# Early load of the first query/key weights, one PSUM bank per group for the first projection, and later splitting of the first value weights

A Trainium2 kernel in raw Bass, reviewed for correctness before it was run.

## The reference

~~~python
import jax, jax.numpy as jnp
from jax import lax
import numpy as np
D_MODEL = 1024
BATCH = 1
SEQ = 1024
DEPTH = 1
CHUNK = 64
EPS = 1e-6
A_HEADS = 8
A_WIDTH = D_MODEL // 2
A_HEAD_DIM = A_WIDTH // A_HEADS
A_LEFT_CHUNKS = 8
A_BAND = (A_LEFT_CHUNKS + 1) * CHUNK
REL_CLIP = 2 * CHUNK
B_HEADS = 4
B_V_WIDTH = D_MODEL // 2
B_QK_WIDTH = B_V_WIDTH // 2
B_KEY_DIM = B_QK_WIDTH // B_HEADS
B_VAL_DIM = B_V_WIDTH // B_HEADS
B_GATE_RANK = 16
B_GATE_TEMP = 16.0
N_BRANCH = 2
IN_SPLIT = (A_WIDTH, A_WIDTH, A_WIDTH,
            B_QK_WIDTH, B_QK_WIDTH, B_V_WIDTH,
            B_V_WIDTH, B_GATE_RANK,
            N_BRANCH * D_MODEL)
IN_COLS = sum(IN_SPLIT)
SPLIT_POINTS = tuple(sum(IN_SPLIT[:i + 1]) for i in range(len(IN_SPLIT) - 1))
N_GROUPS = 4
EXPERTS_PER_GROUP = 8
N_EXPERTS = N_GROUPS * EXPERTS_PER_GROUP
TOP_K = 2
D_EXPERT = D_MODEL // 4
kernel_name = "hybrid_chunkattn_gla_hiermoe"
def rms_norm(x, gain):
    xf = x.astype(jnp.float32)
    y = xf * lax.rsqrt(jnp.mean(xf * xf, axis=-1, keepdims=True) + EPS)
    return (y * gain.astype(jnp.float32)).astype(x.dtype)
def chunk_band_attention(q, k, v, q_gain, k_gain, rel_bias):
    b_, s_, h_, dh = q.shape
    nc = s_ // CHUNK
    pad = A_LEFT_CHUNKS * CHUNK
    q = rms_norm(q, q_gain) * (dh ** -0.5)
    k = rms_norm(k, k_gain)
    k_pad = jnp.pad(k, ((0, 0), (pad, 0), (0, 0), (0, 0)))
    v_pad = jnp.pad(v, ((0, 0), (pad, 0), (0, 0), (0, 0)))
    q_pos = jnp.arange(CHUNK)[:, None] + pad
    k_pos = jnp.arange(A_BAND)[None, :]
    rel = jnp.clip(q_pos - k_pos, -REL_CLIP, REL_CLIP) + REL_CLIP
    bias = jnp.transpose(rel_bias[rel], (2, 0, 1)).astype(jnp.float32)
    q_chunks = jnp.transpose(q.reshape(b_, nc, CHUNK, h_, dh), (1, 0, 2, 3, 4))
    def one_chunk(args):
        c, q_c = args
        start = c * CHUNK
        k_band = lax.dynamic_slice_in_dim(k_pad, start, A_BAND, axis=1)
        v_band = lax.dynamic_slice_in_dim(v_pad, start, A_BAND, axis=1)
        s = jnp.einsum('bqhd,bkhd->bhqk', q_c, k_band).astype(jnp.float32) + bias
        valid = (start + jnp.arange(A_BAND)) >= pad
        s = jnp.where(valid[None, None, None, :], s, -jnp.inf)
        p = jax.nn.softmax(s, axis=-1).astype(v.dtype)
        return jnp.einsum('bhqk,bkhd->bqhd', p, v_band)
    out = lax.map(one_chunk, (jnp.arange(nc), q_chunks))
    return jnp.transpose(out, (1, 0, 2, 3, 4)).reshape(b_, s_, h_ * dh)
def gla_chunked(q, k, v, log_a):
    b_, s_, h_, dk = q.shape
    dv = v.shape[-1]
    nc = s_ // CHUNK
    out_dtype = v.dtype
    def to_chunks(t):
        t = t.astype(jnp.float32).reshape(b_, nc, CHUNK, h_, t.shape[-1])
        return jnp.transpose(t, (1, 0, 3, 2, 4))
    qc = to_chunks(q) * (dk ** -0.5)
    kc, vc, gc = to_chunks(k), to_chunks(v), to_chunks(log_a)
    causal = jnp.tril(jnp.ones((CHUNK, CHUNK), dtype=bool))
    def step(state, inp):
        q_c, k_c, v_c, g_c = inp
        b = jnp.cumsum(g_c, axis=2)
        o_inter = jnp.einsum('bhck,bhkv->bhcv', q_c * jnp.exp(b), state)
        diff = b[:, :, :, None, :] - b[:, :, None, :, :]
        decay = jnp.exp(jnp.where(causal[:, :, None], diff, -jnp.inf))
        attn = jnp.einsum('bhik,bhjk,bhijk->bhij', q_c, k_c, decay)
        o_intra = jnp.einsum('bhij,bhjv->bhiv', attn, v_c)
        b_last = b[:, :, -1:, :]
        new_state = (jnp.exp(b_last[:, :, 0, :])[..., None] * state
                     + jnp.einsum('bhck,bhcv->bhkv', k_c * jnp.exp(b_last - b), v_c))
        return new_state, o_inter + o_intra
    state0 = jnp.zeros((b_, h_, dk, dv), jnp.float32)
    _, o = lax.scan(step, state0, (qc, kc, vc, gc))
    o = jnp.transpose(o, (1, 0, 3, 2, 4)).reshape(b_, s_, h_, dv)
    return o.astype(out_dtype)
def hier_moe(h, w_group, b_group, w_router, b_router, w_gate, w_up, w_down):
    shape = h.shape
    hf = h.reshape(-1, shape[-1])
    t_ = hf.shape[0]
    g_prob = jax.nn.softmax((hf @ w_group).astype(jnp.float32) + b_group, axis=-1)
    g_top, g_idx = lax.top_k(g_prob, 1)
    e_logits = ((hf @ w_router).astype(jnp.float32) + b_router).reshape(t_, N_GROUPS, EXPERTS_PER_GROUP)
    e_in_group = jnp.take_along_axis(e_logits, g_idx[:, :, None], axis=1)[:, 0]
    e_top, e_idx = lax.top_k(e_in_group, TOP_K)
    e_w = jax.nn.softmax(e_top, axis=-1) * g_top
    expert_id = g_idx * EXPERTS_PER_GROUP + e_idx
    gates = jnp.sum(jax.nn.one_hot(expert_id, N_EXPERTS, dtype=jnp.float32) * e_w[..., None], axis=1)
    gates = gates.astype(h.dtype)
    y = jnp.zeros_like(hf)
    for e in range(N_EXPERTS):
        a = jax.nn.silu(hf @ w_gate[e]) * (hf @ w_up[e])
        y = y + gates[:, e:e + 1] * (a @ w_down[e])
    return y.reshape(shape)
def setup_inputs(seed: int = 0) -> dict:
    key = jax.random.key(seed)
    ks = jax.random.split(key, 20)
    f32 = jnp.float32
    def nrm(k, shape, scale):
        return jax.random.normal(k, shape, f32) * scale
    return {
        "x": nrm(ks[0], (BATCH, SEQ, D_MODEL), 1.0),
        "norm_mix_gain": 1.0 + nrm(ks[1], (DEPTH, D_MODEL), 0.02),
        "w_in": nrm(ks[2], (DEPTH, D_MODEL, IN_COLS), D_MODEL ** -0.5),
        "a_q_gain": 1.0 + nrm(ks[3], (DEPTH, A_HEADS, A_HEAD_DIM), 0.02),
        "a_k_gain": 1.0 + nrm(ks[4], (DEPTH, A_HEADS, A_HEAD_DIM), 0.02),
        "rel_bias": nrm(ks[5], (2 * REL_CLIP + 1, A_HEADS), 0.2),
        "b_gate_up": nrm(ks[6], (DEPTH, B_GATE_RANK, B_QK_WIDTH), B_GATE_RANK ** -0.5),
        "b_gate_bias": nrm(ks[7], (DEPTH, B_QK_WIDTH), 0.1),
        "b_out_gain": 1.0 + nrm(ks[8], (DEPTH, B_HEADS, B_VAL_DIM), 0.02),
        "proj_a": nrm(ks[9], (DEPTH, A_WIDTH, D_MODEL), A_WIDTH ** -0.5),
        "proj_b": nrm(ks[10], (DEPTH, B_V_WIDTH, D_MODEL), B_V_WIDTH ** -0.5),
        "w_out": nrm(ks[11], (DEPTH, D_MODEL, D_MODEL), D_MODEL ** -0.5),
        "norm_ffn_gain": 1.0 + nrm(ks[12], (DEPTH, D_MODEL), 0.02),
        "w_group": nrm(ks[13], (DEPTH, D_MODEL, N_GROUPS), D_MODEL ** -0.5),
        "b_group": nrm(ks[14], (DEPTH, N_GROUPS), 0.01),
        "w_router": nrm(ks[15], (DEPTH, D_MODEL, N_EXPERTS), D_MODEL ** -0.5),
        "b_router": nrm(ks[16], (DEPTH, N_EXPERTS), 0.01),
        "w_gate": nrm(ks[17], (DEPTH, N_EXPERTS, D_MODEL, D_EXPERT), D_MODEL ** -0.5),
        "w_up": nrm(ks[18], (DEPTH, N_EXPERTS, D_MODEL, D_EXPERT), D_MODEL ** -0.5),
        "w_down": nrm(ks[19], (DEPTH, N_EXPERTS, D_EXPERT, D_MODEL), D_EXPERT ** -0.5),
    }
def reference(x, norm_mix_gain, w_in, a_q_gain, a_k_gain, rel_bias, b_gate_up, b_gate_bias,
              b_out_gain, proj_a, proj_b, w_out, norm_ffn_gain, w_group, b_group, w_router,
              b_router, w_gate, w_up, w_down):
    b_, s_, _ = x.shape
    for l in range(DEPTH):
        h = rms_norm(x, norm_mix_gain[l])
        u = h @ w_in[l]
        a_q, a_k, a_v, b_q, b_k, b_v, b_r, b_lr, gate_cols = jnp.split(u, SPLIT_POINTS, axis=-1)
        y_a = chunk_band_attention(a_q.reshape(b_, s_, A_HEADS, A_HEAD_DIM),
                                   a_k.reshape(b_, s_, A_HEADS, A_HEAD_DIM),
                                   a_v.reshape(b_, s_, A_HEADS, A_HEAD_DIM),
                                   a_q_gain[l], a_k_gain[l], rel_bias)
        log_a = jax.nn.log_sigmoid((b_lr @ b_gate_up[l]).astype(jnp.float32)
                                   + b_gate_bias[l].astype(jnp.float32)) / B_GATE_TEMP
        o_b = gla_chunked(b_q.reshape(b_, s_, B_HEADS, B_KEY_DIM),
                          b_k.reshape(b_, s_, B_HEADS, B_KEY_DIM),
                          b_v.reshape(b_, s_, B_HEADS, B_VAL_DIM),
                          log_a.reshape(b_, s_, B_HEADS, B_KEY_DIM))
        y_b = rms_norm(o_b, b_out_gain[l]).reshape(b_, s_, B_V_WIDTH) * jax.nn.silu(b_r)
        g_a, g_b = jnp.split(jax.nn.sigmoid(gate_cols), N_BRANCH, axis=-1)
        merged = g_a * (y_a @ proj_a[l]) + g_b * (y_b @ proj_b[l])
        x = x + merged @ w_out[l]
        h = rms_norm(x, norm_ffn_gain[l])
        x = x + hier_moe(h, w_group[l], b_group[l], w_router[l], b_router[l],
                         w_gate[l], w_up[l], w_down[l])
    return x
_drawn_inputs = setup_inputs
def setup_inputs(seed=0):
    import zlib
    import numpy as np
    out = dict(_drawn_inputs(seed))
    spreads = {}
    factors = {'a_q_gain': 8.0,
     'a_k_gain': 7.702,
     'rel_bias': 3.043,
     'b_out_gain': 3.476,
     'b_group': 11.924,
     'b_router': 3.285}
    for name, (base, spread) in spreads.items():
        noise = np.random.default_rng([zlib.crc32(name.encode()), seed]).standard_normal(out[name].shape)
        drawn = base * np.exp(spread * noise) if base else spread * noise
        out[name] = __import__('jax').numpy.asarray(drawn.astype(out[name].dtype))
    for name, factor in factors.items():
        out[name] = (out[name] * factor).astype(out[name].dtype)
    return out
~~~

## The kernel before

This version passed the check below.

Parts that the change does not touch are left out, as marked.

~~~python
from contextlib import ExitStack
import concourse.bass as bass
from concourse import mybir
ALU = mybir.AluOpType
ACT = mybir.ActivationFunctionType
AX = mybir.AxisListType
F32 = mybir.dt.float32
F32R = mybir.dt.float32r
I32 = mybir.dt.int32
U32 = mybir.dt.uint32
P = 128
D = 1024
SEQ = 1024
T = SEQ // P
KD = D // P
EPS = 1e-6
CHUNK = 64
LEFT = 8
HALF = 512
A_W, A_H, A_D = 512, 8, 64
A_PAIRS = A_H // 2
BAND_T = LEFT * CHUNK // P + 1
BANDW = BAND_T * P
B_V, B_QK, B_H, B_DK, B_DV, RANK = 512, 256, 4, 64, 128, 16
B_PAIRS = B_H // 2
GATE_TEMP = 16.0
LEVELS = 8
NG, EPG, NE = 4, 8, 32
DE = 256
MAX_OVER = 2 * SEQ // P
TILES = NE + MAX_OVER
NEG = -1e30
# ... lines 33 to 39 left out
def layer_kernel(nc, x, g1, wv, wqk, wlr, wd, wout, qg, kg, bog, gup, gbias, relx, g2p, wr, br,
# ... lines 41 to 48 left out
    with ExitStack() as top:
        def sem(name):
            return top.enter_context(nc.semaphore(name))
        def sb(name, shape, dt=F32, ctx=top):
            return ctx.enter_context(nc.sbuf_tensor(name, shape, dt))
        ps = top.enter_context(nc.psum_tensor("ps", [P, 8, HALF], F32))
# ... lines 55 to 58 left out
        ones = sb("ones", [P, P])
        head_mean = sb("head_mean", [P, P])
        tri16 = sb("tri16", [P, P])
        before = sb("before", [P, P])
# ... lines 63 to 66 left out
        bog_sb = sb("bog_sb", [P, B_H])
        lgt = sb("lgt", [P, T, NG + NE])
        eps_sb = sb("eps_sb", [P, 1])
        c_pool = sem("c_pool")
        c_dve = sem("c_dve")
        yaT = sb("yaT", [P, A_W // P, SEQ])
        ybT = sb("ybT", [P, B_V // P, SEQ])
        hT = sb("hT", [P, KD, SEQ])
        mid = ExitStack()
        va = sb("va", [P, T, A_W], ctx=mid)
        vb = sb("vb", [P, T, B_V], ctx=mid)
        rs = sb("rs", [P, T, B_V], ctx=mid)
        with ExitStack() as st:
            wraw = [a[:].rearrange("p a (b c) -> p (a b) c", c=HALF) for a in (yaT, ybT)]
            wvH = [sb(f"wvH{u}", [P, KD, HALF], F32R, ctx=st) for u in range(2)]
            wvL = [sb(f"wvL{u}", [P, KD, HALF], F32R, ctx=st) for u in range(2)]
            hsH = [sb(f"hsH{u}", [P, KD, P], F32R, ctx=st) for u in range(2)]
            hsL = [sb(f"hsL{u}", [P, KD, P], F32R, ctx=st) for u in range(2)]
            xin = [rs[:, 2 * u:2 * u + 2, :].rearrange("p a b -> p (a b)") for u in range(2)]
            hn = [rs[:, 4 + 2 * u:6 + 2 * u, :].rearrange("p a b -> p (a b)") for u in range(2)]
            msq = sb("msq", [P, 2], ctx=st)
            rstd = sb("rstd", [P, 2], ctx=st)
            sg = [sb(f"sg{u}", [P, HALF], ctx=st) for u in range(2)]
            x_in = [sem(f"x_in{u}") for u in range(2)]
            wraw_in = [sem(f"wraw_in{n}") for n in range(4)]
            msq_ready = sem("msq_ready")
            rms_ready = sem("rms_ready")
# ... lines 94 to 99 left out
            wvH_ready = sem("wvH_ready")
            wvL_ready = sem("wvL_ready")
            v_psum = sem("v_psum")
            v_taken = sem("v_taken")
# ... lines 104 to 111 left out
            with nc.Block() as block:
                @block.sync
                def _(sp):
# ... lines 115 to 119 left out
                    for n in range(2):
                        ks = slice(n * KD // 2, (n + 1) * KD // 2)
                        sp.dma_start(wraw[0][:, ks, :], wv[:, ks, 0:HALF]).then_inc(wraw_in[n], 16)
                    for t in range(2, 4):
                        sp.wait_ge(hn_ready, t - 1)
                        sp.dma_start(xin[t % 2], x_t[t]).then_inc(x_in[t % 2], 16)
                    sp.dma_start(wraw[1][:], wv[:, :, HALF:2 * HALF]).then_inc(wraw_in[2], 16)
                    with sp.Fori(2, T // 2) as i:
                        for u in range(2):
                            sp.wait_ge(hn_ready, i * 2 + u - 1)
                            sp.dma_start(xin[u], x_t[i * 2 + u]).then_inc(x_in[u], 16)
                    sp.wait_ge(wvL_ready, KD)
                    sp.dma_start(wraw[0][:], wv[:, :, 2 * HALF:3 * HALF]).then_inc(wraw_in[3], 16)
                @block.scalar
                def _(act):
                    act.wait_ge(c_pool, 10)
                    def mean_square(t, u, n):
                        act.wait_ge(x_in[u], n * 16)
                        nc.scalar.activation(hn[u], xin[u], ACT.Square, scale=D ** -0.5,
                                             accum_out=msq[:, u:u + 1]).then_inc(msq_ready, 1)
                        act.wait_ge(msq_ready, t + 1)
                        nc.scalar.activation(msq[:, u:u + 1], msq[:, u:u + 1], ACT.Sqrt,
                                             bias=eps_sb[:]).then_inc(rms_ready, 1)
                    def load_of(t, u):
                        return (t - u) // 2 + 1
                    def high_weights(g, k):
                        nc.scalar.copy(wvH[g % 2][:, bass.ds(k, 1), :],
                                       wraw[g % 2][:, bass.ds(k, 1), :]).then_inc(wvH_ready, 1)
                    def take(g, t, u):
                        q = t + g * T
                        act.wait_ge(v_psum, q + 3)
                        if g < 2:
                            nc.scalar.copy((va, vb)[g][:, bass.ds(t, 1), :],
                                           ps[:, 4 + u:5 + u, :]).then_inc(v_taken, 1)
                        else:
                            act.wait_ge(v_taken, q + 1)
                            nc.scalar.activation(sg[u][:], ps[:, 4 + u, :], ACT.Sigmoid).then_inc(sg_ready, 1)
                    def step_of(g):
                        def step(t, u):
                            q = t + g * T
                            peeled = isinstance(t, int)
                            if g == 0:
                                act.wait_ge(hT_ready, t + 3)
                            act.wait_ge(v_psum, q + 1)
                            nc.scalar.copy(hsH[u][:], hT[:, :, bass.ds(t * P, P)]).then_inc(hsH_ready, 1)
                            if g == 0 and not (peeled and t == T - 1):
                                mean_square(t + 1, 1 - u, load_of(t + 1, 1 - u))
                            if peeled and t == 0:
                                if g > 0:
                                    take(g - 1, T - 1, 1)
                            else:
                                take(g, t - 1, 1 - u)
                                if g < 2:
                                    act.wait_ge(wraw_in[2 + g], 16)
                                    high_weights(g + 1, t - 1)
                                    if peeled:
                                        high_weights(g + 1, KD - 1)
                        return step
                    mean_square(0, 0, 1)
                    for k in range(KD):
                        act.wait_ge(wraw_in[k * 2 // KD], 16)
                        high_weights(0, k)
                    for g in range(3):
                        over_tiles(act, step_of(g))
                    take(2, T - 1, 1)
                @block.gpsimd
                def _(pool):
                    link = Chain(pool, c_pool)
                    link(nc.gpsimd.memset(ident[:], 0.0))
                    link(nc.gpsimd.affine_select(out=ident[:], in_=ident[:], compare_op=ALU.not_equal, fill=1.0,
                                                 base=0, pattern=[[-1, P]], channel_multiplier=1))
                    link(nc.gpsimd.memset(ones[:], 1.0))
                    link(nc.gpsimd.memset(eps_sb[:], EPS))
                    link(nc.gpsimd.memset(head_mean[:], 0.0))
                    for h in range(2):
                        link(nc.gpsimd.memset(head_mean[h * A_D:(h + 1) * A_D, h * A_D:(h + 1) * A_D], 1.0 / A_D))
                    link(nc.gpsimd.memset(tri16[:], 1.0 / GATE_TEMP))
                    link(nc.gpsimd.affine_select(out=tri16[:], in_=tri16[:], compare_op=ALU.is_ge, fill=0.0,
# ... lines 198 to 201 left out
                def _(dve):
                    dve.sem_inc(hT_ready, 2)
                    dve.wait_ge(load_small, 64)
                    def normalise(t, u):
# ... lines 206 to 208 left out
                        nc.vector.tensor_scalar(hn[u], xin[u], rstd[:, u:u + 1], None, ALU.mult).then_inc(hn_ready, 1)
                    def rest_of_weights(g, k):
                        dve.wait_ge(wvH_ready, k + g * KD + 1)
                        nc.vector.tensor_tensor(wvL[g % 2][:, bass.ds(k, 1), :], wraw[g % 2][:, bass.ds(k, 1), :],
                                                wvH[g % 2][:, bass.ds(k, 1), :].bitcast(F32),
                                                ALU.subtract).then_inc(wvL_ready, 1)
                    def swish(t, u):
                        dve.wait_ge(sg_ready, t + 1)
                        nc.vector.tensor_tensor(rs[:, bass.ds(t, 1), :], ps[:, 4 + u:5 + u, :],
                                                sg[u][:].unsqueeze(1), ALU.mult).then_inc(v_taken, 1)
                    def step_of(g):
                        def step(t, u):
                            peeled = isinstance(t, int)
                            tile = hT[:, :, bass.ds(t * P, P)]
                            if g == 0:
                                dve.wait_ge(hT_psum, t + 1)
                                nc.vector.tensor_tensor(tile, psT[u].rearrange("p (k c) -> p k c", k=KD),
                                                        g1_sb[:].unsqueeze(2).broadcast_to([P, KD, P]),
                                                        ALU.mult).then_inc(hT_ready, 1)
                            dve.wait_ge(hsH_ready, t + g * T + 1)
                            nc.vector.tensor_tensor(hsL[u][:], tile, hsH[u][:].bitcast(F32),
                                                    ALU.subtract).then_inc(hsL_ready, 1)
                            if g == 0 and not (peeled and t == T - 1):
                                normalise(t + 1, 1 - u)
                            if not (peeled and t == 0):
                                if g < 2:
                                    rest_of_weights(g + 1, t - 1)
                                    if peeled:
                                        rest_of_weights(g + 1, KD - 1)
                                else:
                                    swish(t - 1, 1 - u)
                        return step
                    normalise(0, 0)
                    for k in range(KD):
                        rest_of_weights(0, k)
                    for g in range(3):
                        over_tiles(dve, step_of(g))
                    swish(T - 1, 1)
                @block.tensor
                def _(pe):
                    pe.sem_inc(v_psum, 2)
                    pe.sem_inc(v_taken, 2)
                    pe.wait_ge(c_pool, 10)
                    def transposes(t, u):
                        pe.wait_ge(hn_ready, t + 1)
                        pe.wait_ge(hT_ready, t + 1)
                        for k in range(KD):
                            mm = pe.transpose(psT[u][:, k * P:(k + 1) * P], hn[u][:, k * P:(k + 1) * P], ident[:])
                        mm.then_inc(hT_psum, 1)
                    def step_of(g):
                        def step(t, u):
                            q = t + g * T
                            peeled = isinstance(t, int)
                            if g == 0 and not (peeled and t == T - 1):
                                transposes(t + 1, 1 - u)
                            pe.wait_ge(hsL_ready, q + 1)
                            pe.wait_ge(v_taken, q + 1)
                            for k in range(KD):
                                if peeled and t == 0:
                                    pe.wait_ge(wvL_ready, g * KD + k + 1)
                                for n, (h, w) in enumerate(((hsH, wvH), (hsL, wvH), (hsH, wvL))):
                                    mm = pe.matmul(ps[:, 4 + u, :], h[u][:, k, :], w[g % 2][:, k, :],
                                                   start=(k == 0 and n == 0), stop=(k == KD - 1 and n == 2))
                            mm.then_inc(v_psum, 1)
                        return step
                    transposes(0, 0)
                    for g in range(3):
                        over_tiles(pe, step_of(g))
        UN = 2 * T
        BU = 2 * UN
        ahead = ExitStack()
        w_sb = [sb(f"w_sb{u}", [P, KD, 2 * P], ctx=ahead) for u in range(2)]
        raw = sb("raw", [P, 2, 2, SEQ], ctx=ahead)
        w_in = [sem(f"w_in{u}") for u in range(2)]
        with ExitStack() as st:
            qn = [sb(f"qn{u}", [P, SEQ], ctx=st) for u in range(2)]
            kn = [sb(f"kn{u}", [P, SEQ], ctx=st) for u in range(2)]
            sq = sb("sq", [P, 2, SEQ], ctx=st)
            bias = [sb(f"bias{u}", [P, 2, BANDW], ctx=st) for u in range(2)]
            ng = [sb(f"ng{u}", [P, BANDW], ctx=st) for u in range(2)]
            pr = [sb(f"pr{u}", [P, BANDW], ctx=st) for u in range(2)]
            prT = [sb(f"prT{u}", [P, BANDW], ctx=st) for u in range(2)]
            nmax = sb("nmax", [P, 2], ctx=st)
            rsum = sb("rsum", [P, 4], ctx=st)
            rinv = sb("rinv", [P, 2], ctx=st)
            ya = [sb(f"ya{u}", [P, P], ctx=st) for u in range(2)]
            bias_in = [sem(f"bias_in{u}") for u in range(2)]
            nx_psum = sem("nx_psum")
            nx_taken = sem("nx_taken")
            raw_sq = sem("raw_sq")
            logs = sem("logs")
            roots = sem("roots")
# ... lines 301 to 314 left out
                return m // UN, t, m % 2, t + 1 - n, n
            s_ps = [ps[:, 0:2, :].rearrange("p b c -> p (b c)"), ps[:, 2:4, :].rearrange("p b c -> p (b c)")]
            tr_ps = ps[:, 4:6, :].rearrange("p b c -> p (b c)")
            yT_ps = ps[:, 5, P:2 * P]
            share = [4, 4, 3, 3, 2, 3, 3, 2]
            PROJ_U = len(share)
            mm_of = [range(KD + sum(share[:u]), KD + sum(share[:u + 1])) for u in range(PROJ_U)]
            group_end = {u: m[-1] // KD for u, m in enumerate(mm_of) if (m[-1] + 1) % KD == 0}
            ROOT_U = PROJ_U + 4
            with nc.Block() as block:
                @block.sync
                def _(sp):
                    for u in range(2):
                        sp.dma_start(w_sb[u][:], wqk[u]).then_inc(w_in[u], 16)
                    def load_bias(pair, u):
                        sp.dma_start(bias[u][0:CHUNK, :, 0:BANDW - CHUNK],
                                     relx[pair, 0:CHUNK, :, 0:BANDW - CHUNK]).then_inc(bias_in[u], 16)
                        sp.dma_start(bias[u][CHUNK:P, :, CHUNK:BANDW],
                                     relx[pair, CHUNK:P, :, CHUNK:BANDW]).then_inc(bias_in[u], 16)
                    for u in range(2):
                        load_bias(u, u)
                    for pair in range(2, A_PAIRS + 2):
                        u = pair % 2
                        sp.wait_ge(nx_psum, (pair - 2) * 8 + 4)
                        sp.dma_start(w_sb[u][:], wqk[pair]).then_inc(w_in[u], 16)
                        if pair < A_PAIRS:
                            sp.wait_ge(neg_ready, (pair - 1) * UN + 2)
                            load_bias(pair, u)
                @block.tensor
                def _(pe):
                    pe.sem_inc(probT_psum, 2)
                    pe.sem_inc(pv_psum, 2)
                    def project(par, uses, n):
                        g, k = n // KD, n % KD
                        if k == 0:
                            pe.wait_ge(nx_taken, uses + g + 1)
                        mm = pe.matmul(ps[:, 7, :], w_sb[par][:, k, (g // 2) * P:(g // 2 + 1) * P],
                                       hT[:, k, (g % 2) * HALF:(g % 2 + 1) * HALF],
                                       start=(k == 0), stop=(k == KD - 1))
                        if k == KD - 1:
                            mm.then_inc(nx_psum, 1)
                    def mean_square(uses, n0, j):
                        pe.wait_ge(raw_sq, n0 + j + 1)
                        pe.wait_ge(nx_taken, uses + 4 + j + 1)
                        pe.matmul(ps[:, 7, :], head_mean[:], sq[:, j // 2, (j % 2) * HALF:(j % 2 + 1) * HALF],
                                  start=True, stop=True).then_inc(nx_psum, 1)
                    pe.wait_ge(w_in[0], 16)
                    for n in range(4 * KD):
                        project(0, 0, n)
                    for j in range(4):
                        mean_square(0, 0, j)
                    pe.wait_ge(w_in[1], 16)
                    for n in range(KD):
                        project(1, 8, n)
                    with pe.Fori(0, A_PAIRS // 2) as i:
                        n0 = i * BU
                        for s in range(BU + 2):
                            if s < BU:
# ... lines 373 to 378 left out
                                pe.wait_ge(neg_ready, n0 + s + 1)
                                for c in range(0, nk * P, HALF):
                                    w = min(HALF, nk * P - c)
                                    mm = pe.matmul(s_ps[s % 2][:, c:c + w], qn[pp][hd, t * P:(t + 1) * P],
                                                   kn[pp][hd, k0 * P + c:k0 * P + c + w], start=True, stop=True)
# ... lines 384 to 389 left out
                                elif su == ROOT_U:
                                    pe.wait_ge(w_in[pp], i * 16 + 32)
                                    for n in range(KD):
                                        project(pp, nxt * 8 + 8, n)
                            if 0 <= s - 1 < BU:
# ... lines 395 to 401 left out
                                if m == 0:
                                    pe.wait_ge(yaT_done, i * 2 * T + 1)
                                if m >= 3 and m % 2 == 1:
                                    pe.wait_ge(ya_ready, n0 + m + 3)
                                    mm = pe.transpose(yT_ps, ya[(m - 3) // 2 % 2][:], ident[:])
# ... lines 407 to 413 left out
                                    mm = pe.matmul(ps[:, 6, h * A_D:(h + 1) * A_D], prT[m % 2][:, j * P:(j + 1) * P],
                                                   va[:, k0 + j, bass.ds((i * 2 + pp) * P + h * A_D, A_D)],
                                                   start=(j == 0), stop=(j == nk - 1))
                                mm.then_inc(pv_psum, 1)
                        pe.wait_ge(ya_ready, n0 + BU + 4)
                        pe.transpose(yT_ps, ya[1][:], ident[:]).then_inc(last_psum, 1)
                @block.scalar
                def _(act):
                    act.sem_inc(prob_ready, 2)
                    act.sem_inc(probT_ready, 1)
                    act.sem_inc(yaT_done, 1)
                    act.sem_inc(nx_taken, 1)
                    def take_projection(par, uses, g):
                        act.wait_ge(nx_psum, uses + g + 1)
                        cols = slice((g % 2) * HALF, (g % 2 + 1) * HALF)
                        nc.scalar.activation(sq[:, g // 2, cols], ps[:, 7, :], ACT.Square).then_inc(raw_sq, 1)
                        nc.scalar.copy(raw[:, par, g // 2, cols], ps[:, 7, :]).then_inc(nx_taken, 1)
                    def take_mean_square(uses, j):
                        act.wait_ge(nx_psum, uses + 4 + j + 1)
                        nc.scalar.copy(sq[:, j // 2, (j % 2) * HALF:(j % 2 + 1) * HALF],
                                       ps[:, 7, :]).then_inc(nx_taken, 1)
                    def take_roots(pair):
                        act.wait_ge(nx_taken, pair * 8 + 9)
                        nc.scalar.activation(sq[:], sq[:], ACT.Ln, bias=eps_sb[:]).then_inc(logs, 1)
                        act.wait_ge(logs, pair + 1)
                        nc.scalar.activation(sq[:], sq[:], ACT.Exp, scale=-0.5).then_inc(roots, 1)
                    def take_tile(i, tt):
                        nc.scalar.activation(yaT[:, i * 2 + tt // T, (tt % T) * P:(tt % T + 1) * P], yT_ps,
                                             ACT.Copy).then_inc(yaT_done, 1)
                    for g in range(4):
                        take_projection(0, 0, g)
                    for j in range(4):
                        take_mean_square(0, j)
                    take_roots(0)
                    act.wait_ge(norm_done, 2)
                    take_projection(1, 8, 0)
                    with act.Fori(0, A_PAIRS // 2) as i:
                        n0 = i * BU
                        for s in range(BU + 1):
                            if s < BU:
                                pp, t, h, k0, nk = unit(s)
                                w = nk * P
                                su, nxt = s % UN, i * 2 + pp + 1
                                if su - 1 in group_end:
                                    take_projection(1 - pp, nxt * 8, group_end[su - 1])
                                if su == ROOT_U + 1:
                                    act.wait_ge(norm_done, nxt * 2 + 2)
                                    take_projection(pp, nxt * 8 + 8, 0)
                                act.wait_ge(neg_ready, n0 + s + 3)
                                act.wait_ge(probT_psum, n0 + s + 1)
# ... lines 464 to 467 left out
                                if 0 <= su - PROJ_U < 4:
                                    take_mean_square(nxt * 8, su - PROJ_U)
                            if 0 <= s - 1 < BU:
                                m = s - 1
                                w = unit(m)[4] * P
                                act.wait_ge(probT_psum, n0 + m + 3)
                                if m >= 3 and m % 2 == 1:
                                    take_tile(i, (m - 3) // 2)
                                act.wait_ge(pv_psum, n0 + m + 1)
                                nc.scalar.copy(prT[m % 2][:, :w], tr_ps[:, :w]).then_inc(probT_ready, 1)
                            if s < BU and s % UN == ROOT_U - 1:
                                take_roots(i * 2 + s // UN + 1)
                        act.wait_ge(last_psum, i + 1)
# ... lines 481 to 483 left out
                def _(dve):
# ... lines 485 to 490 left out
                    for u in range(2):
                        link0(nc.vector.memset(bias[u][0:CHUNK, :, BANDW - CHUNK:BANDW], NEG))
                        link0(nc.vector.memset(bias[u][CHUNK:P, :, 0:CHUNK], NEG))
                    def norm(pair, par, b):
                        gain, dst = ((qg_sb, qn), (kg_sb, kn))[b]
                        dve.wait_ge(roots, pair + 1)
                        nc.vector.scalar_tensor_tensor(out=dst[par][:], in0=raw[:, par, b, :],
                                                       scalar=gain[:, bass.ds(pair, 1)], in1=sq[:, b, :],
                                                       op0=ALU.mult, op1=ALU.mult).then_inc(norm_done, 1)
                    norm(0, 0, 0)
                    norm(0, 0, 1)
                    with dve.Fori(0, A_PAIRS // 2) as i:
                        n0 = i * BU
                        link = Chain(dve, band_dve, i * BU)
                        for s in range(BU + 2):
# ... lines 506 to 517 left out
                            if 0 <= s - 2:
# ... lines 519 to 525 left out
                                nc.vector.tensor_scalar(ya[t % 2][:, h * A_D:(h + 1) * A_D],
                                                        ps[:, 6, h * A_D:(h + 1) * A_D], rinv[:, h:h + 1], None,
                                                        ALU.mult).then_inc(ya_ready, 1)
                            if s < BU and s % UN == ROOT_U:
                                for b in range(2):
                                    norm(i * 2 + s // UN + 1, 1 - s // UN, b)
        with ExitStack() as st:
# ... lines 533 to 548 left out
            qe = sb("qe", [P, SEQ], ctx=st)
            kdT = w_sb[0][:, 4:8, :].rearrange("p k (a c) -> p (k a) c", c=P)
            df = [sb(f"df{u}", [P, SEQ], ctx=st) for u in range(2)]
            ef = [t1, t2]
# ... lines 553 to 559 left out
            ors = sb("ors", [P, 2, 2], ctx=st)
            yb = [w_sb[0][:, u, :] for u in range(2)]
            g_consts = sem("g_consts")
            iota_ready = sem("iota_ready")
# ... lines 564 to 594 left out
            NL = LEVELS - 1
            with nc.Block() as block:
# ... lines 597 to 606 left out
                def _(pe):
                    pe.sem_inc(ybT_psum, 2)
                    pe.wait_ge(load_small, 64 + 48)
                    for half in range(2):
                        for k in range(KD):
                            mm = pe.matmul(ps[0:RANK, 6 + half, :], wlr_sb[:, k, :],
                                           hT[:, k, half * HALF:(half + 1) * HALF],
                                           start=(k == 0), stop=(k == KD - 1))
                    mm.then_inc(lr_psum, 1)
                    pe.wait_ge(w_in[1], 48)
                    def project_second(b):
                        for half in range(1 - b, 2):
                            for k in range(KD):
                                mm = pe.matmul(ps[:, 2 * b + half, :], w_sb[1][:, k, b * P:(b + 1) * P],
                                               hT[:, k, half * HALF:(half + 1) * HALF],
                                               start=(k == 0), stop=(k == KD - 1))
                        mm.then_inc(g_qk_psum, 1)
                    with pe.Fori(0, B_PAIRS) as p:
# ... lines 625 to 647 left out
                        for l in range(LEVELS):
# ... lines 649 to 651 left out
                            if l >= 2:
                                pe.wait_ge(att_part, p * LEVELS + l - 1)
                            kk, qq = (bk, bq) if l == 0 else (kl[l % 2], ql[l % 2])
                            for n in range(2 * T):
                                t, h = n % T, n // T
# ... lines 657 to 687 left out
                def _(act):
                    act.sem_inc(g_qk_ready, 1)
                    act.wait_ge(lr_psum, 1)
                    nc.scalar.copy(lrT[:], ps[0:RANK, 6:8, :].rearrange("p b c -> p (b c)")).then_inc(lr_ready, 1)
                    act.sem_inc(g_raw_ready, 1)
                    with act.Fori(0, B_PAIRS) as p:
                        act.wait_ge(g_raw_ready, p + 1)
                        act.wait_ge(yb_ready, p * T + 2)
                        rw = raw[:, bass.ds(p, 1), :, :].squeeze(1)
                        nc.scalar.activation(bq[:], rw[:, 0, :], ACT.Copy, scale=B_DK ** -0.5).then_inc(g_qk_ready, 1)
                        nc.scalar.activation(bk[:], rw[:, 1, :], ACT.Copy).then_inc(g_qk_ready, 1)
# ... lines 699 to 707 left out
                        act.wait_ge(kd_psum, p + 1)
                        nc.scalar.copy(kdT, two(4).rearrange("p (t c) -> p t c", c=P)).then_inc(kdT_ready, 1)
                        with act.If(p < 1):
                            act.wait_ge(g_qk_psum, 1)
                            nc.scalar.copy(raw[:, 1, 0, HALF:], ps[:, 1, :])
                            act.wait_ge(g_qk_psum, 2)
                            nc.scalar.copy(raw[:, 1, 1, :], two(2)).then_inc(g_raw_ready, 1)
                        for l in range(1, LEVELS):
                            act.wait_ge(diff_ready, p * NL + l)
                            nc.scalar.activation(ef[l % 2][:], df[l % 2][:], ACT.Exp).then_inc(exp_ready, 1)
                        for t in range(T):
                            act.wait_ge(o_psum, p * T + t + 1)
                            act.wait_ge(yb_ready, p * T + t + 1)
                            for h in range(2):
                                nc.scalar.activation(junk[:, h, :], ps[:, (t % 2) * 2 + h, 0:P], ACT.Square,
                                                     scale=B_DV ** -0.5,
                                                     accum_out=oms[:, t % 2, h:h + 1]).then_inc(oms_ready, 1)
# ... lines 725 to 728 left out
                def _(dve):
# ... lines 730 to 750 left out
                    with dve.Fori(0, B_PAIRS) as p:
# ... lines 752 to 798 left out
                        for t in range(T + 1):
                            if t < T:
                                dve.wait_ge(u_psum, p * T + t + 1)
                                for h in range(2):
                                    hd = slice(h * B_DK, (h + 1) * B_DK)
                                    u = ps[hd, 4 + t % 2, h * P:(h + 1) * P]
                                    if t == 0:
                                        ins = nc.vector.tensor_copy(state[0][hd, :], u)
                                    else:
                                        ins = nc.vector.scalar_tensor_tensor(
                                            out=state[t % 2][hd, :], in0=state[(t - 1) % 2][hd, :],
# ... lines 810 to 838 left out
        with ExitStack() as st:
            GATES = 2 * KD * P
            PA, PB = GATES, GATES + (A_W // P) * P
            WD = PB + (B_V // P) * P
# ... lines 843 to 859 left out
            with nc.Block() as block:
# ... lines 861 to 902 left out
                def _(act):
                    def split_weights(u, n):
                        act.wait_ge(wd_in[u], n * 16)
                        nc.scalar.copy(wH[u][:], wd_sb[u][:, 0:GATES]).then_inc(wH_ready, 1)
                    def sigmoids(n, half):
                        act.wait_ge(d_psum, n + 5)
                        act.wait_ge(m_done, n + 1)
                        nc.scalar.activation(gs[half][:], ps[:, half * 4:half * 4 + 2, :],
                                             ACT.Sigmoid).then_inc(gs_ready, 1)
                    nc.scalar.copy(hH[:, 0, :], hT[:, 0, :]).then_inc(hH_ready, 1)
                    split_weights(0, 1)
                    for k in range(1, KD):
                        nc.scalar.copy(hH[:, k, :], hT[:, k, :]).then_inc(hH_ready, 1)
                    split_weights(1, 1)
                    for n in range(2):
# ... lines 918 to 926 left out
                def _(dve):
                    dve.sem_inc(m_done, 2)
                    def rest_of_weights(d, u):
                        dve.wait_ge(wH_ready, d + 1)
                        nc.vector.tensor_tensor(wL[u][:], wd_sb[u][:, 0:GATES], wH[u][:].bitcast(F32),
# ... lines 932 to 959 left out
        WR = 4
        FIRST = 2
# ... lines 962 to 970 left out
        with ExitStack() as st:
# ... lines 972 to 996 left out
            with nc.Block() as block:
# ... lines 998 to 1021 left out
                def _(pe):
                    pe.sem_inc(o_psum2, 2)
                    pe.sem_inc(h2T_psum, 2)
                    def project(t, u, first=False):
                        pe.wait_ge(m_staged, t + 1)
                        pe.wait_ge(x2_ready, t + 1)
# ... lines 1028 to 1061 left out
                def _(act):
                    with act.Fori(0, T // 2) as i:
                        for u in range(2):
# ... lines 1065 to 1073 left out
                            act.wait_ge(h2T_psum, t + 3)
                            nc.scalar.copy(h2T[:].rearrange("p k c -> p (k c)"), two(4)).then_inc(h2T_ready, 1)
                    for u in range(2):
                        act.wait_ge(h2_stored[u], 16 + 16 * (T // 2))
# ... lines 1078 to 1118 left out
        with ExitStack() as st:
# ... lines 1120 to 1136 left out
            M = [f("M0", [P, T, NE]), f("M1", [P, T, NE])]
# ... lines 1138 to 1149 left out
            R = f("R", [P, 2, T, P])
            O = f("O", [P, 2, T, TILES])
# ... lines 1152 to 1286 left out
        with ExitStack() as st:
# ... lines 1288 to 1324 left out
            def transposes(pe, src, pieces, dst):
                for k in range(pieces):
                    mm = pe.transpose(dst[:, k * P:(k + 1) * P], src[:, k * P:(k + 1) * P], ident[:])
                return mm
            def gate_up(pe, u, w, bank):
                for k in range(KD):
                    mm = pe.matmul(ps[:, bank, :], hgT[u][:, k, :], wgu[w][:, k, :, :].rearrange("p a f -> p (a f)"),
# ... lines 1332 to 1343 left out
            with nc.Block() as block:
# ... lines 1345 to 1487 left out
                def _(act):
                    act.sem_inc(hgT_ready, 1)
                    act.wait_ge(hgT_psum, 3)
                    nc.scalar.copy(hgT[0][:].rearrange("p k c -> p (k c)"), two(0)).then_inc(hgT_ready, 1)
                    with act.Fori(0, NE // 2) as i:
                        for u in range(2):
# ... lines 1494 to 1497 left out
                            act.wait_ge(hgT_psum, t + 4)
                            nc.scalar.copy(hgT[1 - u][:].rearrange("p k c -> p (k c)"), two(0)).then_inc(hgT_ready, 1)
                    over = act.value_load(n_over[0:1, 0:1], min_val=0, max_val=MAX_OVER)
                    with act.Fori(0, MAX_OVER) as o:
# ... lines 1502 to 1579 left out
def kernel(**inputs):
# ... lines 1581 to 1586 left out
    def rows(w):
        return w.reshape(-1, P, w.shape[1]).transpose(1, 0, 2)
    def cols(v):
        return v.reshape(-1, P).T
    o = [0, 512, 1024, 1536, 1792, 2048, 2560, 3072, 3088, 5136]
# ... lines 1592 to 1615 left out
    args = [nc.dram_tensor(n, v.shape, my.dt.from_np(v.dtype), kind="ExternalInput").ap() for n, v in arrays.items()]
    args.append(nc.dram_tensor("out_0", (SEQ, D), F32, kind="ExternalOutput").ap())
    args.append(nc.dram_tensor("h2_rows", (SEQ, D), F32, kind="Internal").ap())
    args.append(nc.dram_tensor("y_rows", (2 * SEQ, D), F32, kind="Internal").ap())
# ... lines 1620 to 1623 left out
~~~

## The change

The change shortens the start of the first two stages. The weights of query/key pair 0 are fetched during the value projection into the idle half of `ybT` (`w_first`), so the attention stage can project at once while `w_sb[0]` is filled with pair 2 straight away. Pair 0's four projection groups and four mean-square matmuls get a PSUM bank each, so TensorE does not wait for ScalarE to empty bank 7. In the value stage, the split of the first weights into high and low parts moves behind the first tile's `hsH`/`hsL` work, so normalisation and transposes start without waiting for those weights.

~~~diff
--- before.py
+++ after.py
@@ -75,8 +75,10 @@
         mid = ExitStack()
         va = sb("va", [P, T, A_W], ctx=mid)
         vb = sb("vb", [P, T, B_V], ctx=mid)
         rs = sb("rs", [P, T, B_V], ctx=mid)
+        w_in = [sem(f"w_in{u}") for u in range(2)]
+        w_first = ybT[:, 0:2, :].rearrange("p a (b c) -> p (a b) c", c=2 * P)
         with ExitStack() as st:
             wraw = [a[:].rearrange("p a (b c) -> p (a b) c", c=HALF) for a in (yaT, ybT)]
             wvH = [sb(f"wvH{u}", [P, KD, HALF], F32R, ctx=st) for u in range(2)]
             wvL = [sb(f"wvL{u}", [P, KD, HALF], F32R, ctx=st) for u in range(2)]
@@ -129,8 +131,10 @@
                             sp.wait_ge(hn_ready, i * 2 + u - 1)
                             sp.dma_start(xin[u], x_t[i * 2 + u]).then_inc(x_in[u], 16)
                     sp.wait_ge(wvL_ready, KD)
                     sp.dma_start(wraw[0][:], wv[:, :, 2 * HALF:3 * HALF]).then_inc(wraw_in[3], 16)
+                    sp.wait_ge(wvL_ready, 2 * KD)
+                    sp.dma_start(w_first, wqk[0]).then_inc(w_in[0], 16)
                 @block.scalar
                 def _(act):
                     act.wait_ge(c_pool, 10)
                     def mean_square(t, u, n):
@@ -164,9 +168,13 @@
                             nc.scalar.copy(hsH[u][:], hT[:, :, bass.ds(t * P, P)]).then_inc(hsH_ready, 1)
                             if g == 0 and not (peeled and t == T - 1):
                                 mean_square(t + 1, 1 - u, load_of(t + 1, 1 - u))
                             if peeled and t == 0:
-                                if g > 0:
+                                if g == 0:
+                                    for k in range(KD):
+                                        act.wait_ge(wraw_in[k * 2 // KD], 16)
+                                        high_weights(0, k)
+                                else:
                                     take(g - 1, T - 1, 1)
                             else:
                                 take(g, t - 1, 1 - u)
                                 if g < 2:
@@ -175,11 +183,8 @@
                                     if peeled:
                                         high_weights(g + 1, KD - 1)
                         return step
                     mean_square(0, 0, 1)
-                    for k in range(KD):
-                        act.wait_ge(wraw_in[k * 2 // KD], 16)
-                        high_weights(0, k)
                     for g in range(3):
                         over_tiles(act, step_of(g))
                     take(2, T - 1, 1)
                 @block.gpsimd
@@ -229,19 +234,20 @@
                             nc.vector.tensor_tensor(hsL[u][:], tile, hsH[u][:].bitcast(F32),
                                                     ALU.subtract).then_inc(hsL_ready, 1)
                             if g == 0 and not (peeled and t == T - 1):
                                 normalise(t + 1, 1 - u)
-                            if not (peeled and t == 0):
+                            if peeled and t == 0:
+                                for k in range(KD if g == 0 else 0):
+                                    rest_of_weights(0, k)
+                            else:
                                 if g < 2:
                                     rest_of_weights(g + 1, t - 1)
                                     if peeled:
                                         rest_of_weights(g + 1, KD - 1)
                                 else:
                                     swish(t - 1, 1 - u)
                         return step
                     normalise(0, 0)
-                    for k in range(KD):
-                        rest_of_weights(0, k)
                     for g in range(3):
                         over_tiles(dve, step_of(g))
                     swish(T - 1, 1)
                 @block.tensor
@@ -278,9 +284,8 @@
         BU = 2 * UN
         ahead = ExitStack()
         w_sb = [sb(f"w_sb{u}", [P, KD, 2 * P], ctx=ahead) for u in range(2)]
         raw = sb("raw", [P, 2, 2, SEQ], ctx=ahead)
-        w_in = [sem(f"w_in{u}") for u in range(2)]
         with ExitStack() as st:
             qn = [sb(f"qn{u}", [P, SEQ], ctx=st) for u in range(2)]
             kn = [sb(f"kn{u}", [P, SEQ], ctx=st) for u in range(2)]
             sq = sb("sq", [P, 2, SEQ], ctx=st)
@@ -323,10 +328,9 @@
             ROOT_U = PROJ_U + 4
             with nc.Block() as block:
                 @block.sync
                 def _(sp):
-                    for u in range(2):
-                        sp.dma_start(w_sb[u][:], wqk[u]).then_inc(w_in[u], 16)
+                    sp.dma_start(w_sb[1][:], wqk[1]).then_inc(w_in[1], 16)
                     def load_bias(pair, u):
                         sp.dma_start(bias[u][0:CHUNK, :, 0:BANDW - CHUNK],
                                      relx[pair, 0:CHUNK, :, 0:BANDW - CHUNK]).then_inc(bias_in[u], 16)
                         sp.dma_start(bias[u][CHUNK:P, :, CHUNK:BANDW],
@@ -334,9 +338,10 @@
                     for u in range(2):
                         load_bias(u, u)
                     for pair in range(2, A_PAIRS + 2):
                         u = pair % 2
-                        sp.wait_ge(nx_psum, (pair - 2) * 8 + 4)
+                        if pair > 2:
+                            sp.wait_ge(nx_psum, (pair - 2) * 8 + 4)
                         sp.dma_start(w_sb[u][:], wqk[pair]).then_inc(w_in[u], 16)
                         if pair < A_PAIRS:
                             sp.wait_ge(neg_ready, (pair - 1) * UN + 2)
                             load_bias(pair, u)
@@ -345,19 +350,22 @@
                     pe.sem_inc(probT_psum, 2)
                     pe.sem_inc(pv_psum, 2)
                     def project(par, uses, n):
                         g, k = n // KD, n % KD
-                        if k == 0:
+                        first = isinstance(uses, int) and uses == 0
+                        if k == 0 and not first:
                             pe.wait_ge(nx_taken, uses + g + 1)
-                        mm = pe.matmul(ps[:, 7, :], w_sb[par][:, k, (g // 2) * P:(g // 2 + 1) * P],
+                        mm = pe.matmul(ps[:, g if first else 7, :], (w_first if first else w_sb[par])[:, k, (g // 2) * P:(g // 2 + 1) * P],
                                        hT[:, k, (g % 2) * HALF:(g % 2 + 1) * HALF],
                                        start=(k == 0), stop=(k == KD - 1))
                         if k == KD - 1:
                             mm.then_inc(nx_psum, 1)
                     def mean_square(uses, n0, j):
                         pe.wait_ge(raw_sq, n0 + j + 1)
-                        pe.wait_ge(nx_taken, uses + 4 + j + 1)
-                        pe.matmul(ps[:, 7, :], head_mean[:], sq[:, j // 2, (j % 2) * HALF:(j % 2 + 1) * HALF],
+                        first = isinstance(uses, int) and uses == 0
+                        if not first:
+                            pe.wait_ge(nx_taken, uses + 4 + j + 1)
+                        pe.matmul(ps[:, 4 + j if first else 7, :], head_mean[:], sq[:, j // 2, (j % 2) * HALF:(j % 2 + 1) * HALF],
                                   start=True, stop=True).then_inc(nx_psum, 1)
                     pe.wait_ge(w_in[0], 16)
                     for n in range(4 * KD):
                         project(0, 0, n)
@@ -422,17 +430,17 @@
                     act.sem_inc(prob_ready, 2)
                     act.sem_inc(probT_ready, 1)
                     act.sem_inc(yaT_done, 1)
                     act.sem_inc(nx_taken, 1)
-                    def take_projection(par, uses, g):
+                    def take_projection(par, uses, g, bank=7):
                         act.wait_ge(nx_psum, uses + g + 1)
                         cols = slice((g % 2) * HALF, (g % 2 + 1) * HALF)
-                        nc.scalar.activation(sq[:, g // 2, cols], ps[:, 7, :], ACT.Square).then_inc(raw_sq, 1)
-                        nc.scalar.copy(raw[:, par, g // 2, cols], ps[:, 7, :]).then_inc(nx_taken, 1)
-                    def take_mean_square(uses, j):
+                        nc.scalar.activation(sq[:, g // 2, cols], ps[:, bank, :], ACT.Square).then_inc(raw_sq, 1)
+                        nc.scalar.copy(raw[:, par, g // 2, cols], ps[:, bank, :]).then_inc(nx_taken, 1)
+                    def take_mean_square(uses, j, bank=7):
                         act.wait_ge(nx_psum, uses + 4 + j + 1)
                         nc.scalar.copy(sq[:, j // 2, (j % 2) * HALF:(j % 2 + 1) * HALF],
-                                       ps[:, 7, :]).then_inc(nx_taken, 1)
+                                       ps[:, bank, :]).then_inc(nx_taken, 1)
                     def take_roots(pair):
                         act.wait_ge(nx_taken, pair * 8 + 9)
                         nc.scalar.activation(sq[:], sq[:], ACT.Ln, bias=eps_sb[:]).then_inc(logs, 1)
                         act.wait_ge(logs, pair + 1)
@@ -440,11 +448,11 @@
                     def take_tile(i, tt):
                         nc.scalar.activation(yaT[:, i * 2 + tt // T, (tt % T) * P:(tt % T + 1) * P], yT_ps,
                                              ACT.Copy).then_inc(yaT_done, 1)
                     for g in range(4):
-                        take_projection(0, 0, g)
+                        take_projection(0, 0, g, bank=g)
                     for j in range(4):
-                        take_mean_square(0, j)
+                        take_mean_square(0, j, bank=4 + j)
                     take_roots(0)
                     act.wait_ge(norm_done, 2)
                     take_projection(1, 8, 0)
                     with act.Fori(0, A_PAIRS // 2) as i:
~~~

## The check

The check is the build for the chip, then a run in the instruction-level simulator with its race detector on. The run must end, and the outputs must be finite and agree with the reference within bounds. The ways it can end:

A. it passes
B. a data race: two accesses to the same memory (SBUF, PSUM or DRAM) that nothing orders, a PSUM bank conflict among them
C. a semaphore race: a wait that different increments can meet, or an increment or clear that is not ordered with a wait and can change what the wait sees
D. deadlock or hang: instructions wait on each other for ever, whether the build finds the cycle, the simulator stops, or the run times out
E. NaN or inf turns up in an output or on the way
F. wrong values: finite, but they differ from the reference by more than the check allows
G. a read of memory that was never written or still holds another tile's data, or an access out of bounds
H. the build refuses the kernel: no space, an operand or instruction that the hardware rules do not allow, or a check of the builder such as low-precision accumulation
I. the chip stops the program with an error

## The review, before the run

**Value stage order.** ScalarE runs `mean_square(0)`, the `hsH` copy of tile 0, `mean_square(1)`, then `high_weights(0, k)`. VectorE runs `normalise(0)`, `hT` tile 0, `hsL`, `normalise(1)`, then `rest_of_weights(0, k)`. TensorE needs `hn_ready` 2 for `transposes(1, 1)`, then `hsL_ready` 1 and `wvL_ready` k+1. None of these waits on a later one, so there is no cycle. Totals of `wvH_ready` and `wvL_ready` stay at 24 and in order g = 0, 1, 2. For g > 0 the t = 0 branch is unchanged.

**`w_first` storage.** `ybT[:, 0:2, :]` becomes [128, 8, 256], the shape of `w_sb`. It overlaps `wraw[1]`, read only for g = 1. `sp.wait_ge(wvL_ready, 2 * KD)` follows VectorE's last read of it. Each of those reads waited on `wvH_ready`, so ScalarE's reads are covered too. Attention writes `yaT`, not `ybT`. Safe.

**`first` flag.** Only `project(0, 0, n)` and `mean_square(0, 0, j)` pass the integer 0. The prologue's other call passes 8, and the loop's values come from the trip register. Safe.

**PSUM banks.** Projections use banks 0–3 and mean squares 4–7, each written once. ScalarE reads bank g after `nx_psum` g+1, and bank 4+j after 4+j+1. Before TensorE reuses any bank, `project(1, 8, 0)` waits `nx_taken` 9. That is the seed 1 plus four projection copies plus four mean-square copies. The Square reads are covered by `raw_sq` 4. So the scores in banks 0–3 and the transposes in 4–5 come later. Safe.

**`sq` and `raw`.** ScalarE overwrites a quarter of `sq` only after `nx_psum` shows that matmul done. Safe.

**`w_sb[0]` bytes.** Pair 0 no longer reads `w_sb[0]`, so filling it early with pair 2 harms no reader. The block boundary separates it from the freed stage-one tensors. Safe as data.

**`w_in[0]` counts: the least trusted place.** Three DMAs raise it: `w_first` (to 16), pair 2 (to 32), pair 4 (to 48). TensorE waits `pe.wait_ge(w_in[0], 16)` before reading `w_first`, and 32 before projecting pair 2.

Before the change, pair 2's DMA stood behind `sp.wait_ge(nx_psum, 4)`. That count comes from matmuls TensorE issues after its wait for 16, so the second +16 could not begin until the first had been consumed. Now `if pair > 2:` drops this wait for pair 2.

SyncE never waits for `w_first` to land. In the attention block it issues `w_sb[1]`, four bias loads, and then `wqk[2]` with `.then_inc(w_in[0], 16)`. Nothing orders that increment after TensorE's wait for 16, or after completion of the `w_first` DMA. A block boundary joins the engines, but no line shown makes it wait for a DMA. The code itself waits on `h2_stored` at the end of a later block.

So up to 32 increments from two DMAs can be outstanding, and the wait for 16 can be met by a mix, or by pair 2's load alone. The Trainium skill's DMA page says completion is not FIFO per issuing engine and asks for one semaphore per in-flight slot. In time, `w_first` should land long before, since g = 1 and g = 2 still run after its issue. Values would then come out right, but a detector that goes by order rather than timing has no edge to accept.

The other semaphores keep the discipline. The four `wraw_in` loads each have their own. Pairs 3, 4 and 5 keep `nx_psum` 12, 20 and 28.

**Numerics and build.** Same arithmetic, no new SBUF, same number of semaphores.

Chances: A 16%, B 6%, C 72%, D 2%, E 0.5%, F 1%, G 1%, H 1%, I 0.5%.

Forecast: C

## The result

The version failed with a semaphore race.

~~~text
SemaphoreRace: SP (I-1049) increments semaphore 104:w_in0 from 16 to 32 and is not ordered after PE (I-1067)'s wait for it >= 16, which can be met by SP (I-93) (incremented it to 16) and also by this update: on hardware the wait may pass after either.
~~~

## The repair

A later version passed the same check. Against the failing version:

~~~diff
--- before.py
+++ after.py
@@ -333,20 +333,19 @@
                     def load_bias(pair, u):
                         sp.dma_start(bias[u][0:CHUNK, :, 0:BANDW - CHUNK],
                                      relx[pair, 0:CHUNK, :, 0:BANDW - CHUNK]).then_inc(bias_in[u], 16)
                         sp.dma_start(bias[u][CHUNK:P, :, CHUNK:BANDW],
                                      relx[pair, CHUNK:P, :, CHUNK:BANDW]).then_inc(bias_in[u], 16)
                     for u in range(2):
                         load_bias(u, u)
                     for pair in range(2, A_PAIRS + 2):
                         u = pair % 2
-                        if pair > 2:
-                            sp.wait_ge(nx_psum, (pair - 2) * 8 + 4)
+                        sp.wait_ge(nx_psum, (pair - 2) * 8 + 4)
                         sp.dma_start(w_sb[u][:], wqk[pair]).then_inc(w_in[u], 16)
                         if pair < A_PAIRS:
                             sp.wait_ge(neg_ready, (pair - 1) * UN + 2)
                             load_bias(pair, u)
                 @block.tensor
                 def _(pe):
                     pe.sem_inc(probT_psum, 2)
                     pe.sem_inc(pv_psum, 2)
                     def project(par, uses, n):
~~~

## Why

**The lines.** In the failing version three DMAs raise `w_in[0]`, each by 16.

- `sp.dma_start(w_first, wqk[0]).then_inc(w_in[0], 16)` in the value stage takes it to 16.
- `sp.dma_start(w_sb[u][:], wqk[pair]).then_inc(w_in[u], 16)` for pair 2 takes it to 32.
- The same line for pair 4 takes it to 48.

TensorE's first use is `pe.wait_ge(w_in[0], 16)`, just before `project(0, 0, n)` reads `w_first`.

**The broken order.** For pair 2, `if pair > 2:` skips `sp.wait_ge(nx_psum, (pair - 2) * 8 + 4)`. In the attention block SyncE then issues the `w_sb[1]` load, four bias loads and pair 2's load, with no wait between them. TensorE may still stand at its wait for 16 while pair 2's increments arrive.

A wait for at least 16 cannot tell which DMA raised the count. It is meant to prove that `w_first` has landed, but pair 2's increments could help to meet it.

**The message.** Only one update moves `w_in[0]` from 16 to 32, so SP (I-1049) is pair 2's load. SP (I-93), which "incremented it to 16", is the `w_first` load. PE (I-1067) is the wait for 16.

The start value of 16 shows that in the simulated run `w_first` had already completed. The complaint is that no edge places the second update after the wait.

**Why the wait was dropped.** Before the change, the same wait kept pair 2 from overwriting `w_sb[0]` while pair 0's matmuls read it. With pair 0 in `w_first`, that data hazard is gone. The wait had a second job, which was to hold back the increment, and that job remained.

**The repair.** It restores the wait for every pair. For pair 2 the value is (2 - 2) * 8 + 4 = 4.

`nx_psum` reaches 4 only with the fourth projection group of pair 0, whose last matmul TensorE issues after its wait for 16. The chain is: `w_first` lands, the wait passes, the projections run, `nx_psum` reaches 4, and pair 2's load is issued. The second +16 now always follows the wait it could have met.

This cures the fault, because after it only the `w_first` load can meet the wait. The cost is that pair 2's load no longer starts at the head of the block.

The repair diff holds nothing else. The rest of the change stays and passed: the load into `ybT`, the PSUM bank per group, and the moved weight split. None of it by itself made the check fail.

Giving the `w_first` load a semaphore of its own, if one can be freed for it, with the later waits on `w_in[0]` lowered by 16, would keep pair 2's early start. That is not run.

**Not settled.** No run shows `w_first` still in flight when pair 2's load is issued. The text also does not show whether leaving a block waits for outstanding DMAs.

## On a chip

Harm is possible but looks unlikely: the Trainium skill's DMA page reports that two DMAs in flight on one semaphore can let a wait pass early and stale data be read, which here would mean projecting pair 0 with stale bytes of `w_first`. By the code, `w_first` is issued once the split of the second value weights is done, with the matmuls of the second and third weight groups still to run, so it would normally have landed long before; no chip run is shown.

## The review in hindsight

The forecast was right, and the review named the cause that the tool reported. The deciding step was to list every DMA that raises `w_in[0]` with its running total (16, 32, 48) and then ask what held back the second one. It found that the old edge came from `nx_psum`: "so the second +16 could not begin until the first had been consumed", and that `if pair > 2:` removed it.

It also kept the data question apart from the semaphore question: it first called the early fill of `w_sb[0]` "Safe as data", and only then counted the increments. It expected correct values in practice and put F at 1%, which agrees with the simulated count already standing at 16.

## What to carry to other kernels

When a buffer moves and a wait seems to have lost its purpose, check whether that wait also kept the next increment of a shared semaphore behind an earlier wait on it. For each semaphore that several DMAs raise, write down the running totals and check, for each total that some instruction waits for, that every increment beyond it is ordered after that wait or after completion of the DMAs that make up the total. Where loads that are waited for separately are meant to be in flight together, give each its own semaphore, as the Trainium skill's DMA page advises.
